# A change to a kernel

A Trainium2 kernel in Tile. Each change is traced through the code before it is run; then its result is given, and at the end why.

## The inputs

From the reference program:

~~~python
D_MODEL = 1024
BATCH = 1
SEQ = 2048
DEPTH = 1
DEC_BATCH = 8
DEC_SEQ = 1
PAST_LEN = 16384
PAGE_SIZE = 128
D_MIX = D_MODEL
D_A = D_MIX // 2
N_HEADS_A = 8
HEAD_DIM_A = D_A // N_HEADS_A
CHUNK = 128
N_HEADS_B = 8
QK_NOPE_DIM = 64
QK_ROPE_DIM = 32
V_HEAD_DIM = 64
D_B = N_HEADS_B * V_HEAD_DIM
Q_RANK = 384
KV_RANK = 256
D_IN = 2 * D_A + Q_RANK + KV_RANK + QK_ROPE_DIM
D_FF = 2816
CONV_W = 3
ROPE_THETA = 10000.0
EPS = 1e-6
Q_BLOCK = 128
ATTN_SCALE = (QK_NOPE_DIM + QK_ROPE_DIM) ** -0.5
kernel_name = 'hybrid_gmlp_mla_convffn_step'
_first_inputs = setup_inputs
_narrow_inputs = setup_inputs
~~~

The reference program's inputs, by name, type and shape:

~~~text
x_prompt: float32 [1, 2048, 1024]
x_sample: float32 [8, 1, 1024]
cache_kv_latent: float32 [1, 1280, 128, 256]
cache_k_rope: float32 [1, 1280, 128, 32]
state_ffn_conv: float32 [1, 8, 2, 5632]
page_table: int32 [8, 128]
g_mix: float32 [1, 1024]
w_in: float32 [1, 1024, 1696]
g_sgu: float32 [1, 512]
w_spatial: float32 [1, 8, 128, 128]
b_spatial: float32 [1, 8, 128]
g_q: float32 [1, 384]
w_uq: float32 [1, 384, 8, 96]
g_kv: float32 [1, 256]
w_uk: float32 [1, 256, 8, 64]
w_uv: float32 [1, 256, 8, 64]
g_out_a: float32 [1, 512]
g_out_b: float32 [1, 512]
w_out: float32 [1, 1024, 1024]
g_ffn: float32 [1, 1024]
w_up: float32 [1, 1024, 5632]
w_conv: float32 [1, 3, 5632]
b_conv: float32 [1, 5632]
w_down: float32 [1, 2816, 1024]
g_final: float32 [1024]
~~~

## The kernel

This version passes the check below. Parts that the changes do not touch are left out, as marked.

~~~python
from contextlib import ExitStack
import numpy as np
import concourse.bass as bass
import concourse.tile as tile
from concourse import mybir
F32 = mybir.dt.float32
F32R = mybir.dt.float32r
I32 = mybir.dt.int32
AF = mybir.ActivationFunctionType
ALU = mybir.AluOpType
AX = mybir.AxisListType
SPE = mybir.EngineType.SP
D = 1024
SEQ = 2048
# ... lines 15 to 21 left out
FF = 2816
NF = FF // 128
# ... lines 24 to 27 left out
NEG = -1.0e30
# ... lines 29 to 34 left out
TA = 7
# ... lines 36 to 39 left out
T4, T5, T6 = 5, 3, 6
G_MIX, G_Q, G_KV, G_OUT, G_FFN, G_FIN, W_CONV, B_CONV, B_SP = 0, 8, 11, 13, 21, 29, 37, 169, 213
N_GAIN = 221
SWAP = [(i + RD // 2) % RD for i in range(RD)]
def build(tc, A):
    nc = tc.nc
    pe, dve, act, pool = nc.tensor, nc.vector, nc.scalar, nc.gpsimd
    PSUM, DRAM = bass.MemoryType.PSUM, bass.MemoryType.DRAM
    def f(ap):
        return ap.bitcast(F32)
# ... lines 50 to 56 left out
    def mkpool(stack, name, bufs, space=None):
        kw = {} if space is None else {"space": space}
        return stack.enter_context(tc.tile_pool(name=name, bufs=bufs, reuse_waits="tile", **kw))
# ... lines 60 to 67 left out
    def copy(out, in_):
        act.activation(out, in_, AF.Copy)
    top = ExitStack()
    const = top.enter_context(tc.tile_pool(name="const", bufs=1))
# ... lines 72 to 86 left out
    epst = const.tile([128, 1], F32, name="epst")
# ... lines 88 to 91 left out
    def g(base, k):
        return gn[:, base + k:base + k + 1]
# ... lines 94 to 100 left out
    def split_to(hi, lo, src, lo_eng=None):
        copy(hi, src)
        (lo_eng or dve).tensor_sub(lo, src, f(hi))
# ... lines 104 to 107 left out
        act.activation(out, ps, AF.Sqrt, scale=1.0 / n, bias=epst[:, 0:1])
        dve.reciprocal(out, out)
    kv = mkpool(top, "kv", 1)
    def kslot(shape, name, dt=F32):
        return kv.tile(shape, dt, tag="k", bufs=6, name=name)
    def qslot(shape, name, dt=F32):
        return kv.tile(shape, dt, tag="q", bufs=2, name=name)
# ... lines 115 to 128 left out
    with ExitStack() as B:
        wp = mkpool(B, "b_w", 1)
        sb = mkpool(B, "b_s", 2)
# ... lines 132 to 134 left out
        CB = 256
# ... lines 136 to 234 left out
        def samples_q():
# ... lines 236 to 245 left out
            hs = hsx
# ... lines 247 to 263 left out
                t = sb.tile([NS, 512], F32, tag="t1", bufs=1, name="s_t")
# ... lines 265 to 302 left out
            qn = sb.tile([NS, 512], F32, tag="s1", name="s_qn")
# ... lines 304 to 307 left out
            qr = sb.tile([NS, 2, H, RD], F32, tag="s1", name="s_qr")
# ... lines 309 to 337 left out
        def s2(c):
# ... lines 339 to 356 left out
            def rope():
                p1 = pair(wq, 3, 4, cqh, cql)
                t1 = sb.tile([128, 2, CB], F32, tag="t1", bufs=1, name="t1")
                dve.tensor_mul(t1, p1, cs[:, 0, :].unsqueeze(1).to_broadcast([128, 2, CB]))
                t2 = sb.tile([128, 2, CB], F32, tag="t2", bufs=1, name="t2")
# ... lines 362 to 393 left out
        def take(it, n=1):
            for _ in range(n):
                if next(it, 0) == 0:
                    return
# ... lines 398 to 526 left out
    st = {"wait": 0.0, "done": False, "pool": mkpool(smp, "s_pg", SL), "slots": SL, "per": PA}
    def sample_stream():
# ... lines 529 to 534 left out
        pos = {"page": 0, "stage": 0}
        held = {"n": 0}
        def slot(shape, name):
            return st["pool"].tile(shape, F32, tag="pg", bufs=st["slots"], name=name)
        def plan():
# ... lines 540 to 544 left out
            if pos["page"] == NPG:
                pos["page"], pos["stage"] = 0, pos["stage"] + 1
# ... lines 547 to 551 left out
        def load_wx():
            k = 8 - left.pop()
# ... lines 554 to 556 left out
        def pump():
            while held["n"] < st["slots"]:
                if not pending:
# ... lines 560 to 563 left out
                    pending.extend((u, queue[-1][1], b) for b in range(4))
                (s, kind, p0, n), got, b = pending.pop(0)
# ... lines 566 to 580 left out
        def units(s, kind):
            done = 0
            while done < NPG:
# ... lines 584 to 587 left out
                (s_, kind_, p0, n), cts = queue.pop(0)
                assert (s_, kind_) == (s, kind) and len(cts) == 4
# ... lines 590 to 603 left out
        for s in range(2):
# ... lines 605 to 610 left out
            for unit in units(s, 0):
# ... lines 612 to 616 left out
                ps = sps.tile([128, 512], F32, tag="sc", name="sc")
                for m in range(9):
                    for b in range(4):
                        bb = 4 * s + b
                        o = ps[32 * b:32 * b + 32, 0:N]
# ... lines 622 to 627 left out
                dve.tensor_scalar(out=S[:, p0 * 32:p0 * 32 + N], in0=ps[:, 0:N], scalar1=1.0, scalar2=tops[:, j - 1:j] if j else NEG,
                                  op0=ALU.mult, op1=ALU.max, accum_out=tops[:, j:j + 1])
# ... lines 630 to 632 left out
            ps = sps.tile([128, 512], F32, tag="sc", name="scn")
            for b in range(4):
                bb = 4 * s + b
                o = ps[32 * b:32 * b + 32, 0:1]
# ... lines 637 to 642 left out
            for b in range(4):
                dve.tensor_copy(S[32 * b:32 * b + 8, 4096:4097], ps[32 * b:32 * b + 8, 0:1])
# ... lines 645 to 660 left out
            act.activation(nm, p2[:, 0:1], AF.Copy, scale=-SCALE)
            lsums = sc_p.tile([128, 8], F32, tag="lss", bufs=1, name="lsums")
            for j in range(8):
                e = S[:, j * 512:j * 512 + 512 + (j == 7)]
                act.activation(e, e, AF.Exp, scale=SCALE, bias=nm[:, 0:1], accum_out=lsums[:, j:j + 1])
                yield 1500
            lsum = sc_p.tile([128, 1], F32, tag="ls", name="ls")
            dve.tensor_reduce(lsum, lsums, AX.X, ALU.add)
            yield 8000
            p2 = yield from over_g(lsum, ALU.add)
# ... lines 671 to 684 left out
            def turned(p0):
# ... lines 686 to 688 left out
                copy(pT, pp[:, 0:128])
# ... lines 690 to 715 left out
            for b in range(4):
                dve.tensor_scalar(out=ol[32 * b:32 * b + 8, :], in0=po[32 * b:32 * b + 8, 0:256],
                                  scalar1=rd[32 * b:32 * b + 8, 0:1], scalar2=None, op0=ALU.mult)
# ... lines 719 to 723 left out
            copy(olT.rearrange("p a b h -> p (a b h)"), pp[:, 0:256])
# ... lines 725 to 731 left out
            copy(o_all[:, :, 4 * s:4 * s + 4], pp[0:64, 0:32].rearrange("p (h b) -> p h b", h=H))
# ... lines 733 to 740 left out
        dve.tensor_reduce(ss, sq.rearrange("p k t -> p t k"), AX.X, ALU.add)
# ... lines 742 to 744 left out
        dve.tensor_scalar(out=ss, in0=pp[:, 0:NS], scalar1=1.0 / DA, scalar2=EPS, op0=ALU.mult, op1=ALU.add)
        pool.tensor_tensor(out=ss, in0=ss, in1=mhalf[:, 0:1].to_broadcast([128, NS]), op=ALU.pow)
        for k in range(4):
            dve.scalar_tensor_tensor(out=mixs[:, 4 + k, :], in0=ob[:, k, :], scalar=g(G_OUT, 4 + k), in1=ss, op0=ALU.mult, op1=ALU.mult)
        yield 4000
        pp = [sps.tile([128, 512], F32, tag="sc", name="xo"), spo.tile([128, 512], F32, tag="po", name="xo1")]
        for k in range(8):
            w = wx.pop(0)
# ... lines 753 to 767 left out
        aq.dma_start(out=r2_sp[:, SEQ:TOK].rearrange("a t -> t a"), in_=ss)
# ... lines 769 to 773 left out
        copy(a, p)
        aq.dma_start(out=x2_sp[:, SEQ:TOK].rearrange("(k p) t -> p k t", p=128), in_=a)
    stream = sample_stream()
    def step():
        try:
            return next(stream)
# ... lines 780 to 795 left out
    def load_k(h, r):
        kt[h, r] = t = kslot([96, 2, 512], "k", F32R)
        cs = slice(r * 512, r * 512 + 512)
# ... lines 799 to 802 left out
    def load_q(ui):
# ... lines 804 to 809 left out
        cs = slice(c * 512, c * 512 + 512)
# ... lines 811 to 814 left out
    with ExitStack() as Ax:
        wp = mkpool(Ax, "a_w", 1)
        sb = mkpool(Ax, "a_s", 2)
        pm = mkpool(Ax, "a_pm", 3, PSUM)
        pg = mkpool(Ax, "a_pq", 2, PSUM)
# ... lines 820 to 826 left out
        def tile_h(i):
            t, = XA.pop(i)
            hh = sb.tile([128, 8, 128], F32R, tag="hh", name="hh")
            hl = sb.tile([128, 8, 128], F32R, tag="hl", name="hl")
            split_to(hh, hl, t)
            HA[i] = (hh, hl)
        def split_wa(n, k, raw):
            for a in range(2):
                hi, lo = (wa[i][n][k + a] for i in range(2))
                act.activation(hi, raw[:, a, :], AF.Copy, scale=g(G_MIX, k + a))
                dve.scalar_tensor_tensor(out=lo, in0=raw[:, a, :], scalar=g(G_MIX, k + a), in1=f(hi), op0=ALU.mult, op1=ALU.subtract)
        load_rc(0)
        load_rc(1)
        load_xa(1, sb.tile([128, 8, 128], F32, tag="wr", name="xa"))
# ... lines 841 to 849 left out
        def load_ws():
# ... lines 851 to 854 left out
            split_to(ws[0], ws[1], raw)
        lws = load_ws()
        next(lws)
        def rms1(src, n, parts, sqt, eng=dve):
            ss = sb.tile([128, 1], F32, tag="ss", bufs=4, name="ss")
            act.activation(sqt, src, AF.Square, accum_out=ss[0:parts, :])
# ... lines 861 to 871 left out
        def samples_a():
# ... lines 873 to 877 left out
            v = act_in(1, sb.tile([NS, 512], F32, tag="gv", name="sv"))
            t = sb.tile([NS, 512], F32, tag="gv", name="st")
            r = rms1(v, 512, NS, sq_tile()[0:NS, :], pool)
            yield
            act.activation(v, v, AF.Copy, scale=r)
# ... lines 883 to 891 left out
            act.activation(u, u, AF.Copy, scale=r)
# ... lines 893 to 895 left out
        def gate(c, us, vh, vl):
            mix = sb.tile([128, 2, 512], F32, tag="wr", name="mix")
            for h4 in range(2):
                p = pg.tile([128, 4, 2, 64], F32, tag="g", name="gp")
                for i in range(4):
                    h = h4 * 4 + i
                    hd = slice(h * 64, h * 64 + 64)
                    mm3(p[:, i], [(ws[0][:, h, :], ws[1][:, h, :], vh[:, :, hd], vl[:, :, hd])])
                for i in range(4):
                    h = h4 * 4 + i
                    hd = slice(h * 64, h * 64 + 64)
                    dve.scalar_tensor_tensor(out=mix[:, :, hd], in0=p[:, i], scalar=g(B_SP, h), in1=us[:, :, hd], op0=ALU.add, op1=ALU.mult)
            for tt in range(2):
                r = rms1(mix[:, tt, :], 512, 128, sq_tile())
                dve.scalar_tensor_tensor(out=mix[:, tt, :], in0=mix[:, tt, :], scalar=r, in1=gs[:, 1, :], op0=ALU.mult, op1=ALU.mult)
            return mix
        def finish(c, mix):
            todo = []
            for tt in range(2):
# ... lines 915 to 918 left out
                copy(a, p)
# ... lines 920 to 925 left out
        for i in range(16):
            c, tt = divmod(i, 2)
            hh, hl = HA.pop(i)
            if i == 15:
                for it in (load_k(0, 0), load_q(0), load_k(0, 1), load_q(1)):
                    for _ in it:
# ... lines 932 to 937 left out
            if i == 1:
                next(lws, 0)
# ... lines 940 to 943 left out
            for j in (0, 1) if i == 0 else (i,) if i > 1 else ():
                p = pm.tile([128, 512], F32, tag="mm", name="pu")
                proj_a(p, *(HA[1] if j == 1 else (hh, hl)), 0)
                act.activation(us[:, j % 2, :], p, AF.Gelu, scale=RC[j][:, 0:1])
            p = pm.tile([128, 512], F32, tag="mm", name="pv")
            proj_a(p, hh, hl, 1)
            gv = sb.tile([128, 512], F32, tag="gv", name="gv")
            act.activation(gv, p, AF.Gelu, scale=RC[i][:, 0:1])
            r = rms1(gv, 512, 128, sq_tile())
            dve.scalar_tensor_tensor(out=gv, in0=gv, scalar=r, in1=gs[:, 0, :], op0=ALU.mult, op1=ALU.mult)
            split_to(vh[:, tt, :], vl[:, tt, :], gv, pool)
# ... lines 955 to 962 left out
            if i == 15:
# ... lines 964 to 966 left out
                next(su)
        mixed = (7, gate(*done))
        next(su)
        next(su)
# ... lines 971 to 974 left out
        next(su, 0)
    Wo = ExitStack()
    w0 = mkpool(Wo, "o_w0", 1)
    WO_AHEAD = 3
# ... lines 979 to 985 left out
    def load_o(ci):
        cols = slice(ci * CP, ci * CP + CP)
# ... lines 988 to 999 left out
    def split_a(ci, eng):
        hi, lo = MA[ci]
        copy(hi, f(lo))
# ... lines 1003 to 1012 left out
    def norm_scale(ci, rp, R):
# ... lines 1014 to 1016 left out
        for k in range(4):
            dve.scalar_tensor_tensor(out=o[:, k, :], in0=o[:, k, :], scalar=g(G_OUT, 4 + k), in1=R, op0=ALU.mult, op1=ALU.mult)
    def norm_split(ci, tiles, eng):
        o, rd = OR.pop(ci)
        MB[ci] = tiles
        copy(tiles[0], o)
# ... lines 1023 to 1025 left out
    with ExitStack() as At:
        sb = mkpool(At, "t_s", 2)
        psS = mkpool(At, "t_pS", 2, PSUM)
        psT = mkpool(At, "t_pT", 2, PSUM)
        psO = mkpool(At, "t_pO", 2, PSUM)
# ... lines 1031 to 1036 left out
        dve.tensor_scalar(out=mask[:, 384:512], in0=mask[:, 384:512], scalar1=NEG, scalar2=None, op0=ALU.mult)
# ... lines 1038 to 1048 left out
        def load_wo_ahead():
            for k in range(WO_AHEAD):
# ... lines 1051 to 1054 left out
                split_to(wo[0][k], wo[1][k], raw, pool)
# ... lines 1056 to 1058 left out
        def load_some(n):
            while n and jobs:
                if next(jobs[0], 0) == 0:
                    jobs.pop(0)
                else:
                    n -= 1
        def load_next(fn, h, rs):
            if h < H:
                jobs.extend(fn(h, r) for r in rs)
        def scores(ui, h, c, qb, r):
# ... lines 1069 to 1074 left out
            qs = slice(qb * 128, qb * 128 + 128)
# ... lines 1076 to 1080 left out
            init = d["mx"][:, qb, r - 1:r] if r else NEG
            if r < c:
                dve.tensor_scalar(out=s, in0=p, scalar1=1.0, scalar2=init, op0=ALU.mult, op1=ALU.max, accum_out=m)
            else:
                dve.tensor_tensor_reduce(out=s[:, 0:n], in0=p[:, 0:n], in1=mask[:, 512 - n:512], scale=1.0, scalar=init,
                                         op0=ALU.add, op1=ALU.max, accum_out=m)
                pool.tensor_scalar(out=d["nm"][:, qb:qb + 1], in0=m, scalar1=-SCALE, scalar2=None, op0=ALU.mult)
            d["S"][qb, r] = s
            fill(n * 3 / 2.4)
        def expo(ui, h, c, qb, r):
# ... lines 1091 to 1093 left out
            act.activation(s, s, AF.Exp, scale=SCALE, bias=d["nm"][:, qb:qb + 1], accum_out=d["ls"][:, qb, r:r + 1])
# ... lines 1095 to 1097 left out
        def tran(ui, h, c, kb, spare):
            d = U[ui]
            q0, o, n = span(c, kb)
            ks = slice(kb % 4 * 128, kb % 4 * 128 + 128)
# ... lines 1102 to 1106 left out
            split_to(ph[:, 0:n], pl[:, 0:n], p[:, 0:n])
            d["p", kb] = ph, pl
        def prod(ui, h, c, kb):
            d = U[ui]
            q0, o, n = span(c, kb)
            ph, pl = d.pop(("p", kb))
            if kb == 0:
                d["O"] = psO.tile([128, 512], F32, tag="o", name="o")
            v = vt[h, kb // 4][:, kb % 4, :]
            mm(d["O"][:, o:512], v, ph[:, 0:n], kb == 0, False)
            mm(d["O"][:, o:512], v, pl[:, 0:n], False, kb == 4 * c + 3)
            fill(n * 4 / 2.4)
        def out(ui):
            d = U.pop(ui)
# ... lines 1121 to 1123 left out
            copy(t, O[64:128, :])
            dve.tensor_add(t, t, O[0:64, :])
            dve.tensor_reduce(den[:, c, 4 * h:4 * h + 4], d["ls"][:, :, 0:c + 1], AX.X, ALU.add)
# ... lines 1127 to 1134 left out
        def first_norm(ci):
# ... lines 1136 to 1147 left out
            act.activation(R, rp[:, 0:CP], AF.Sqrt, scale=1.0 / DA, bias=epst[:, 0:1])
# ... lines 1149 to 1152 left out
            for k in range(4):
                dve.scalar_tensor_tensor(out=o[:, k, :], in0=o[:, k, :], scalar=g(G_OUT, 4 + k), in1=R, op0=ALU.mult, op1=ALU.mult)
                yield
            OR.pop(ci)
            MB[ci] = hi, lo = [qslot([128, 4, CP], f"mb{i}", F32R) for i in range(2)]
            for k in range(4):
                copy(hi[:, k, :], o[:, k, :])
# ... lines 1160 to 1163 left out
        jobs.extend(load_v(0, r) for r in range(4))
        load_some(99)
        for i in range(NT + DONE + int(DN)):
            if 0 <= i - PROD < NT:
                prod(*keys[i - PROD])
# ... lines 1169 to 1174 left out
            if 0 <= i - 2 < NT:
                ui, h, c, qb, r = rows[i - 2]
                if qb == 3 and r == c:
# ... lines 1178 to 1181 left out
                    elif c:
# ... lines 1183 to 1196 left out
            if i == 14:
                p = psT.tile([128, 512], F32, tag="t", name="spt")
                u = SU.pop()
                for k in range(4):
                    pe.transpose(p[:, k * NS:(k + 1) * NS], u[:, k * 128:(k + 1) * 128], ident[0:NS, 0:NS])
                copy(mixs[:, 0:4, :], p[:, 0:32].rearrange("p (k t) -> p k t", k=4))
            if i in (NT + 1, NT + 2, NT + 3):
                load_wo(WO_AHEAD + i - NT - 1)
            if i == NT + int(T0):
                load_o(seq[0])
            if i == NT + 10:
                load_a(seq[0], (w0.tile([128, 4, CP], F32R, tag="raw", bufs=1, name="ma0"), kslot([128, 4, CP], "ma1", F32R)))
            if i == NT + 20:
                split_a(seq[0], pool)
            if i >= NT + int(T1):
                next(chores, 0)
# ... lines 1213 to 1219 stand in the diff
    GATE, VAL, TMP, wts, later, dlater = {}, {}, {}, {}, [], []
    at = {"g": 0, "v": 0, "w": 0, "dl": 0, "ds": 0}
    def load_g():
        q = at["g"]
        at["g"] += 1
        if q < NU:
            GATE[q] = qslot([128, 8, 128], "graw")
            (sp if q else gq).dma_start(out=GATE[q], in_=A["w_up"][q % NF, 0])
    def load_v():
# ... lines 1229 to 1233 left out
            return
        q, a = divmod(at["v"], 2)
        at["v"] += 1
        if q < NU:
            VAL[2 * q + a] = t = sb.tile([128, 4, 128], F32, tag="vr", bufs=3, name="vraw")
            sp.dma_start(out=t, in_=A["w_up"][q % NF, 1, :, 4 * a:4 * a + 4, :])
    def form(src):
# ... lines 1241 to 1246 stand in the diff
        at["w"] += 1
        if q == NU:
            at["w"] = i
# ... lines 1250 to 1272 stand in the diff
                later.append(load_v)
        if j == 6:
            if q:
                later.append(load_v)
            else:
                later.append(load_g)
    def load_d():
        i = at["dl"]
        at["dl"] += 1
        if i < 4 * NU // 2:
            p, m = divmod(i, 4)
            fi = 2 * p % NF
            DR[i] = t = sb.tile([128, 2, 2, 128], F32, tag="dr", bufs=2, name="draw")
            sp.dma_start(out=t.rearrange("p j m n -> p j (m n)"),
                         in_=A["w_down"][fi * 128:(fi + 2) * 128, m * 256:m * 256 + 256].rearrange("(j p) n -> p j n", p=128))
    def split_d():
        i = at["ds"]
        at["ds"] += 1
        if i < 4 * NU // 2:
            if i % (2 * NF) == 2 * NF - 2 or i == 4 * NU // 2 - 1:
                w = kslot([128, 2, 2, 2, 128], "wd", F32R)
                hi, lo = w[:, 0], w[:, 1]
            else:
                hi, lo = (sb.tile([128, 2, 2, 128], F32R, tag=t, name=t) for t in ("wdh", "wdl"))
            split_to(hi, lo, DR.pop(i), pool)
            wts["d", i] = hi, lo
            dlater.append(load_d)
# ... lines 1300 to 1306 left out
    with ExitStack() as Po:
        wp = mkpool(Po, "o_w", 1)
        sb = mkpool(Po, "o_s", 2)
        pm = mkpool(Po, "o_pm", 4, PSUM)
        pg = mkpool(Po, "o_pg", 2, PSUM)
        for i in range(2):
            wo[i].extend(wp.tile([128, 1024], F32R, name=f"wo{i}_{k}") for k in range(WO_AHEAD, 8))
        def split_wo(k):
            split_to(wo[0][k], wo[1][k], raws.pop(k))
# ... lines 1316 to 1328 left out
        def gemm(p, ci, m, ks):
            ms = slice(m * 128, m * 128 + 128)
# ... lines 1331 to 1360 left out
        def tail(ci):
            cols = slice(ci * CP, ci * CP + CP)
            gq.dma_start(out=x2_cols(ci), in_=XT.pop(ci))
            yield
            rp = pg.tile([128, 512], F32, tag="g", name="rp2")
            mm(rp[:, 0:CP], ones, ACC.pop(ci), True, True)
# ... lines 1367 to 1377 left out
        ps = [pm.tile([128, 512], F32, tag="mm", name="op0") for m in range(4)]
        for k in range(8):
            if 1 < k < 8 - WO_AHEAD:
                split_wo(k + WO_AHEAD)
            for m in range(4):
                gemm(ps[m], seq[0], m, [k])
        denom(len(units) - 1, pg.tile([128, 512], F32, tag="g", name="dT"))
        for m in range(4):
            evac(ps[m], seq[0], m)
        for j, ci in enumerate(seq):
            for m in range(8):
# ... lines 1389 to 1392 left out
                if m == 1 and j > 0:
                    done = tail(seq[j - 1])
                    next(done)
# ... lines 1396 to 1408 left out
                if m in (2, 3) and j > 0:
                    next(done)
                if m == 4 and 0 < j < 7:
                    load_x(seq[j + 1])
                if m == int(T4) and j < 7:
                    split_a(seq[j + 1], pool)
                    norm_j(j + 1)
                    if j < 6:
                        load_o(seq[j + 2])
    Wo.close()
    st["per"] = PF
# ... lines 1420 to 1426 stand in the diff
            hm = BL[b][1]
            return (0, hm), (hm, hm)
        def parts(b):
            return ends(b) if b == NB - 1 else ((0, 512),)
        slots, held = [f"h{i}" for i in range(14)], {}
        def load_h2(b):
            c0, hm = BL[b]
            H, raws = {}, {}
            old = held.copy()
            held.clear()
            h2[b] = H
            def src(k0, nk, h):
                return x2_sp[k0 * 128:(k0 + nk) * 128, c0 + h * hm:c0 + h * hm + hm].rearrange("(k p) t -> p k t", p=128)
            def new(n, dt):
                tag = slots.pop(0)
                return sb.tile([128, 4, 260], dt, tag=tag, bufs=1, name=n), tag
            def raw(n, k=slice(0, 4)):
                if n not in raws:
                    raws[n] = new("r" + n, F32)
                return raws[n][0][:, k, 0:hm]
            def b22(k):
                return xs[k // 2][:, k % 2]
            def load_r():
                R = sb.tile([128, 520], F32, tag="R", bufs=1, name="R")
                gq.dma_start(out=R[:, 0:2 * hm], in_=r2_sp[0, c0:c0 + 2 * hm].partition_broadcast(128))
                return R
            def scale(out, x, k, h):
                dve.scalar_tensor_tensor(out=out, in0=x, scalar=g(G_FFN, k), in1=R[:, h * hm:h * hm + hm], op0=ALU.mult, op1=ALU.mult)
            def whole(n):
                return [(slice(0, 4), raw(n))] if n != "B22" else [(slice(2 * i, 2 * i + 2), xs[i]) for i in range(2)]
            def hi(n):
                pair = [new(n + "h", F32R), new(n + "l", F32R)]
                H[n], held[n] = [t for t, _ in pair], [t for _, t in pair]
                for ks, x in whole(n):
                    act.activation(H[n][0][:, ks, 0:hm], x, AF.Copy)
            def lo(n, eng):
                for ks, x in whole(n):
                    eng.tensor_sub(H[n][1][:, ks, 0:hm], x, f(H[n][0][:, ks, 0:hm]))
                if n != "B22":
                    slots.append(raws.pop(n)[1])
            def free(n):
                slots.extend(old[n])
# ... lines 1469 to 1474 left out
            def temps():
                t = [sb.tile([128, 520], F32, tag=t, bufs=3, name="xk") for t in ("gh", "gl")]
                return [t[:, 0:2 * hm].rearrange("p (k t) -> p k t", k=2) for t in t]
            if b == 0:
# ... lines 1479 to 1483 left out
                for k in range(4):
                    scale(raw("B11", k), x[k][:, 0:hm], k, 0)
                    scale(raw("T3", k), x[k][:, hm:2 * hm], k, 1)
# ... lines 1487 to 1491 left out
                for k in range(4):
                    scale(b22(k), x[4 + k][:, hm:2 * hm], 4 + k, 1)
                sub("T2", "B22", "T1", dve)
                hi("T2")
                for k in range(4):
                    scale(raw("B21", k), x[4 + k][:, 0:hm], 4 + k, 0)
# ... lines 1498 to 1505 left out
            sp.dma_start(out=raw("B11"), in_=src(0, 4, 0))
# ... lines 1507 to 1511 left out
            sp.dma_start(out=raw("B21"), in_=src(4, 4, 0))
            yield
            free("T3")
            sp.dma_start(out=raw("T3"), in_=src(0, 4, 1))
            yield
            free("T1")
            for k in range(4):
                scale(raw("B11", k), raw("B11", k), k, 0)
# ... lines 1520 to 1522 left out
            for i in range(2):
                sp.dma_start(out=xs[i], in_=src(4 + 2 * i, 2, 1))
            for k in range(4):
                scale(raw("B21", k), raw("B21", k), 4 + k, 0)
            yield
            free("B22")
            for k in range(4):
                scale(raw("T3", k), raw("T3", k), k, 1)
# ... lines 1531 to 1534 left out
            for k in range(4):
                scale(b22(k), b22(k), 4 + k, 1)
# ... lines 1537 to 1558 left out
            lo("B22", pool)
            yield
        def load_y(b):
            c0, hm = BL[b]
            for m in range(8):
                m = (m + 4 * (b == 0)) % 8
                t = sb.tile([128, 520], F32, tag=f"y{m}", bufs=1, name=f"y{m}")
                (gq if b == 0 and m > 3 else sp).dma_start(out=t[:, 0:2 * hm], in_=x2_sp[m * 128:(m + 1) * 128, c0:c0 + 2 * hm])
# ... lines 1567 to 1598 stand in the diff
                    y = Y[b][m][:, o:o + nn]
                    dve.tensor_add(y, y, p[:, 0:nn])
                    fill(6 * nn / 2.4)
                if m % 2:
                    dlater.append(split_d)
# ... lines 1604 to 1617 stand in the diff
                m = i % 8
# ... lines 1619 to 1624 stand in the diff
                dve.tensor_add(y, y, ps.pop(m))
                sp.dma_start(out=x3_sp[m * 128:(m + 1) * 128, BL[b][0]:BL[b][0] + 512], in_=y)
                if m % 2 and m != 5:
                    split_d()
                    while dlater:
                        dlater.pop(0)()
                yield
        def late():
# ... lines 1633 to 1637 left out
            for o in range(0, 1536, 512):
                cols = slice(o, o + 512)
# ... lines 1640 to 1655 left out
                act.activation(acc, p, AF.Sqrt, scale=1.0 / D, bias=epst[:, 0:1])
# ... lines 1657 to 1660 left out
                for m in range(8):
                    dve.scalar_tensor_tensor(out=t, in0=t, scalar=g(G_FIN, m), in1=acc, op0=ALU.mult, op1=ALU.mult)
# ... lines 1663 to 1666 left out
                    yield
        def last_pieces(gts):
            b = NB - 1
            acc = sb.tile([128, 260], F32, tag="c0", bufs=2, name="facc")
            acc2 = sb.tile([128, 520], F32, tag="gh", bufs=3, name="facc2")
            ACC[:] = [acc, acc2]
            todo = [(o, nn, m) for o, nn in ends(b) for m in range(8)]
            ps, sqs, late = {}, [], []
# ... lines 1675 to 1686 stand in the diff
                    y = Y[b][m][:, o:o + nn]
                    acc = ACC[0][:, 0:nn]
                    dve.tensor_add(y, y, ps.pop(i - LAG)[:, 0:nn])
                    if o:
                        sq = wide("fsq")
                        act.activation(sq[:, 0:nn], y, AF.Square)
                        sqs.append(sq)
                        if m == 0:
# ... lines 1695 to 1700 left out
                    elif m == 0:
                        act.activation(acc, y, AF.Square)
                    elif m % 2:
                        if m > 3:
                            dve.tensor_add(acc2[:, 0:nn], acc2[:, 0:nn], late.pop()[:, 0:nn])
# ... lines 1706 to 1709 left out
                        elif m > 1:
# ... lines 1711 to 1716 left out
        def root(h):
            o, nn = ends(NB - 1)[h]
            if h == 0:
                t = sb.tile([128, 520], F32, tag="gl", bufs=3, name="fR")
                for i, (a, n) in enumerate(ends(NB - 1)):
# ... lines 1722 to 1725 left out
            else:
                p = SQ.pop()
            R = FR[h]
            act.activation(R, p[:, 0:nn], AF.Sqrt, scale=1.0 / D, bias=epst[:, 0:1])
# ... lines 1730 to 1734 left out
        def scale(h, m, eng, q):
            o, nn = ends(NB - 1)[h]
            c0 = BL[NB - 1][0] + o
            y = Y[NB - 1][m][:, o:o + nn]
            if eng is pool:
                pool.tensor_mul(y, y, FR[h])
                act.activation(y, y, AF.Copy, scale=g(G_FIN, m))
            else:
                dve.scalar_tensor_tensor(out=y, in0=y, scalar=g(G_FIN, m), in1=FR[h], op0=ALU.mult, op1=ALU.mult)
            q.dma_start(out=A["o_y"][m * 128:(m + 1) * 128, c0:c0 + nn], in_=y)
        def scale_pool(h, m, q):
            o, nn = ends(NB - 1)[h]
            c0 = BL[NB - 1][0] + o
            y = Y[NB - 1][m][:, o:o + nn]
            pool.tensor_mul(y, y, FR[h])
            yield
            act.activation(y, y, AF.Copy, scale=g(G_FIN, m))
            q.dma_start(out=A["o_y"][m * 128:(m + 1) * 128, c0:c0 + nn], in_=y)
        def take(it, n):
            for _ in range(n):
                if next(it, 0) == 0:
                    return
# ... lines 1757 to 1773 stand in the diff
                    fn()
                while at["w"] <= 7 * q + j + AHEAD and at["w"] < 7 * NU:
                    split_w()
                take(it, PIECES[odd][j])
                take(side, 1)
# ... lines 1779 to 1816 stand in the diff
            p = pd.tile([128, 512], F32, tag="d", name="rp3")
            R = X0[3][:, 688:688 + CP]
            mm(p[:, 0:CP], ones, ACC3, True, True)
            act.activation(R, p[:, 0:CP], AF.Sqrt, scale=1.0 / D, bias=epst[:, 0:1])
            yield
            yield
            dve.reciprocal(R, R)
            yield
            gq.dma_start(out=r2_sp[:, ci * CP:ci * CP + CP], in_=R[0:1, :])
        ACC3 = ACC.pop(seq[-1])
        h2, ACC, FR, SQ = {}, [], {}, []
        Y = {b: {} for b in range(NB)}
        none = iter(())
# ... lines 1830 to 1833 left out
        hs = load_h2(0)
        side = last_stat()
        take(hs, 3)
        take(side, 99)
        for _ in range(3):
            split_w()
        take(hs, 99)
# ... lines 1841 to 1843 left out
        it, side, slow = none, none, none
        for b in range(NB):
            if b == NB - 1:
                state = st["pool"].tile([128, 2 * NF, 3, NS], F32, tag="pg", bufs=st["slots"], name="state")
                sp.dma_start(out=state[:, :, 0:2, :], in_=A["state"])
                slow = late()
            for fi in range(NF):
                hs = none
                if fi == NF - 1 and b < NB - 1:
# ... lines 1853 to 1871 stand in the diff
                take(it, 99)
# ... lines 1873 to 1888 stand in the diff
                take(it, 1)
            take(r0, 9)
            take(it, 99)
            for m in DA0:
                scale(0, m, dve, sp)
            half = [scale_pool(0, m, sp) for m in range(8) if m not in DA0 + DA1]
            for t in half:
                next(t)
            r1 = root(1)
            take(r1, 1)
            for t in half:
                next(t, 0)
            take(r1, 99)
            for m in DA1:
                scale(0, m, dve, sp)
            for m in range(8):
                scale(1, m, pool if m in DA2 else dve, aq if m % 2 else sp)
    smp.close()
    top.close()
OUTS = {
    "o_y": [D, TOK], "o_plat": [KVR, SEQ], "o_pkr": [RD, SEQ], "o_pconv": [128, 2 * NF, 2],
    "o_slat": [NS, KVR], "o_skr": [NS, RD], "o_sv": [NS, DA], "o_sconv": [128, 2 * NF, 2, NS],
}
def rope_tables(pos):
    half = RD // 2
    inv = np.float32(10000.0) ** (-np.arange(half, dtype=np.float32) / half)
    ang = pos.astype(np.float32)[:, None] * inv
    c, s = np.cos(ang), np.sin(ang)
    return np.concatenate([c, c], 1), np.concatenate([-s, s], 1)
def arrange(i):
# ... lines 1919 to 1936 left out
    wu = i["w_up"][0].reshape(8, 128, 2, NF, 128)
# ... lines 1938 to 1950 left out
    co, si = rope_tables(np.arange(SEQ))
# ... lines 1952 to 1963 left out
    a["state"] = c(i["state_ffn_conv"][0].reshape(NS, 2, 2 * NF, 128).transpose(3, 2, 1, 0))
    return a
def kernel(**inputs):
# ... lines 1967 to 1979 left out
    conv = lambda t: c(t.transpose(*range(2, t.ndim), 1, 0))
    pconv = c(r["o_pconv"].transpose(2, 1, 0).reshape(1, 1, 2, 2 * FF))
    sconv = c(r["o_sconv"].transpose(3, 2, 1, 0).reshape(1, NS, 2, 2 * FF))
    return (
        c(y[:, :SEQ].T)[None],
        c(y[:, SEQ:].T)[:, None],
# ... lines 1986 to 1993 left out
~~~

## The check

Each version is built for the chip and then run in the instruction-level simulator with its race detector on. The run must end, and the outputs must be finite and agree with the reference within bounds. A version can fail by a data race, a semaphore race, a deadlock, NaN or inf, wrong values, a read of memory that it has not written, or a refusal by the build. The simulator fills memory that was never written with NaN and refuses most reads of bytes that still belong to an earlier tile. Tile gives a tile its slot at its first write; tiles of one tag take their slots in the order in which the code first writes them, while other ready work may be reordered; a deadlock over slots is found when the kernel is built.

## Change 1, to the kernel above

~~~diff
--- before.py
+++ after.py
@@ -1213,7 +1213,7 @@
             if i >= 200:
                 next(ahead, 0)
     FORMS = ("B11", "T2", "B21", "T3", "T1", "T4", "B22")
-    PIECES = ((0, 0, 1, 1, 1, 0, 0), (1, 1, 1, 1, 1, 0, 0))
+    PIECES = ((0, 0, 0, 0, 1, 1, 1), (1, 1, 1, 1, 1, 0, 0))
     BL = [(0, 256), (512, 256), (1024, 256), (1536, 260)]
     NB, AHEAD = len(BL), 5
     NU = NB * NF
@@ -1241,6 +1241,11 @@
         w = kslot([128, 2, 4, 128], "wu", F32R)
         split_to(w[:, 0], w[:, 1], src, pool)
         return w
+    def sums(A11, A21, A22):
+        for i in (1, 2):
+            TMP[i] = sb.tile([128, 4, 128], F32, tag=f"t{i}", bufs=1, name=f"t{i}")
+        dve.tensor_add(TMP[1], A21, A22)
+        dve.tensor_sub(TMP[2], TMP[1], A11)
     def split_w():
         i = at["w"]
         q, j = divmod(i, 7)
@@ -1250,23 +1255,22 @@
             return
         A11, A12 = GATE[q][:, 0:4], GATE[q][:, 4:8]
         A21, A22 = VAL[2 * q], VAL[2 * q + 1]
+        if j in (0, 2):
+            src = (A11, A12)[j // 2]
+        elif j == 1:
+            if not q:
+                sums(A11, A21, A22)
+            src = TMP[2]
+        else:
+            src = (A21, TMP[1], A22, TMP[2])[j - 3]
+        wts[i] = form(src)
+        if j == 0 and not i:
+            return
         if j == 0:
-            src = A11
-        elif j == 1:
-            TMP[1] = sb.tile([128, 4, 128], F32, tag="t1", bufs=1, name="t1")
-            TMP[2] = sb.tile([128, 4, 128], F32, tag="t2", bufs=1, name="t2")
-            dve.tensor_add(TMP[1], A21, A22)
-            dve.tensor_sub(TMP[2], TMP[1], A11)
-            src = TMP[2]
-        elif j == 2:
-            src = A12
-        elif j == 3:
+            sums(A11, A21, A22)
+        if j == 2:
             pool.tensor_sub(A21, A11, A21)
             pool.tensor_sub(TMP[2], A12, TMP[2])
-            src = A21
-        else:
-            src = (TMP[1], A22, TMP[2])[j - 4]
-        wts[i] = form(src)
         if j == 4:
             later.append(load_g)
             if q:
@@ -1420,7 +1424,7 @@
     with ExitStack() as Fx:
         one = mkpool(Fx, "f_1", 1)
         sb = mkpool(Fx, "f_s", 2)
-        pu = mkpool(Fx, "f_pu", 1, PSUM)
+        pu = mkpool(Fx, "f_pu", 4, PSUM)
         pd = mkpool(Fx, "f_pd", 2, PSUM)
         halo = one.tile([128, 2 * NF, 2], F32, name="halo")
         def ends(b):
@@ -1567,32 +1571,32 @@
                 Y[b][m] = t
                 if m % 2:
                     yield
-        def conv(b, fi, gv, p, o, m):
-            npr = min(m, max(0, SEQ - BL[b][0] - o))
-            ix = gv * NF + fi
-            w = [g(W_CONV, j * 2 * NF + ix) for j in range(3)]
+        def prompt(b, o, m):
+            return min(m, max(0, SEQ - BL[b][0] - o))
+        def conv_init(b, fi, gv, p, o, m):
+            npr, ix = prompt(b, o, m), gv * NF + fi
             c = sb.tile([128, 260], F32, tag=f"c{gv}", bufs=2, name=f"c{gv}")
             act.activation(p[:, 0:2], halo[:, ix, :], AF.Copy)
-            act.activation(c[:, 0:m], p[:, 2:2 + m], AF.Identity, scale=w[2], bias=g(B_CONV, ix))
+            act.activation(c[:, 0:m], p[:, 2:2 + m], AF.Identity, scale=g(W_CONV, 4 * NF + ix), bias=g(B_CONV, ix))
             act.activation(halo[:, ix, :], p[:, npr:npr + 2], AF.Copy)
-            for j in (1, 0):
-                dve.scalar_tensor_tensor(out=c[:, 0:npr], in0=p[:, j:j + npr], scalar=w[j], in1=c[:, 0:npr], op0=ALU.mult, op1=ALU.add)
             if m > npr:
                 act.activation(state[:, ix, 2, :], p[:, 2 + npr:2 + m], AF.Copy)
+            return c
+        def taps(b, fi, gv, p, c, o, m):
+            npr, ix = prompt(b, o, m), gv * NF + fi
+            for j in (1, 0):
+                dve.scalar_tensor_tensor(out=c[:, 0:npr], in0=p[:, j:j + npr], scalar=g(W_CONV, j * 2 * NF + ix), in1=c[:, 0:npr], op0=ALU.mult, op1=ALU.add)
+            if m > npr:
                 for j in range(2):
-                    dve.scalar_tensor_tensor(out=c[:, npr:m], in0=state[:, ix, j, :], scalar=w[j], in1=c[:, npr:m], op0=ALU.mult, op1=ALU.add)
-            return c
-        def glu(cg, cv, gt, o, m):
-            act.activation(cg[:, 0:m], cg[:, 0:m], AF.Silu)
-            dve.tensor_mul(cv[:, 0:m], cg[:, 0:m], cv[:, 0:m])
-            yield
-            split_to(gt[0][:, o:o + m], gt[1][:, o:o + m], cv[:, 0:m])
+                    dve.scalar_tensor_tensor(out=c[:, npr:m], in0=state[:, ix, j, :], scalar=g(W_CONV, j * 2 * NF + ix), in1=c[:, npr:m], op0=ALU.mult, op1=ALU.add)
         def wd(b, fi, m):
             (hi, lo) = wts["d", 4 * ((b * NF + fi) // 2) + m // 2]
             return lambda j: (hi[:, j, m % 2, :], lo[:, j, m % 2, :])
         def pieces(b, fi, gts):
             for m in range(8):
                 w = wd(b, fi, m)
+                if m == 0:
+                    gts = [G[i] for i in gts]
                 for o, nn in parts(b):
                     p = pd.tile([128, 512], F32, tag="d", name="dp")
                     mm3(p[:, 0:nn], [(*w(j), gt[0][:, o:o + nn], gt[1][:, o:o + nn]) for j, gt in enumerate(gts)])
@@ -1604,14 +1608,14 @@
                 yield
         def wide(name):
             return st["pool"].tile([128, 520], F32, tag="pg", bufs=st["slots"], name=name)
-        BANKS = ("d", "ua", "d", "ub", "ue", "uc")
+        BANKS = ("d", "u", "d", "u", "u", "u")
         def bank(i):
             t = BANKS[i % 6]
             return (pd if t == "d" else pu).tile([128, 512], F32, tag=t, name="lp")
         def ending(b, gts):
             ps = {}
             def part(m, j):
-                w, gt = wd(b, NF - 2, m)(j), gts[j]
+                w, gt = wd(b, NF - 2, m)(j), G[gts[j]]
                 mm3(ps[m], [(*w, gt[0][:, 0:512], gt[1][:, 0:512])], j == 0, j == 1)
                 fill(3 * 512 / 2.4)
             for i in (0, 1, 2, 3, 4, 8, 9, 5, 10, 11, 12, 13, 6, 14, 7, 15):
@@ -1619,6 +1623,7 @@
                 if i < 8:
                     ps[m] = bank(m)
                     part(m, 0)
+                    flush()
                     continue
                 part(m, 1)
                 y = Y[b][m][:, 0:512]
@@ -1675,12 +1680,13 @@
             LAG = 4
             def part(i, j):
                 o, nn, m = todo[i]
-                w, gt = wd(b, NF - 2, m)(j), gts[j]
+                w, gt = wd(b, NF - 2, m)(j), G[gts[j]]
                 mm3(ps[i][:, 0:nn], [(*w, gt[0][:, o:o + nn], gt[1][:, o:o + nn])], j == 0, j == 1)
             for i in range(16 + LAG):
                 if i < 16:
                     ps[i] = bank(i)
                     part(i, 0)
+                    flush()
                 if i >= LAG:
                     o, nn, m = todo[i - LAG]
                     part(i - LAG, 1)
@@ -1757,17 +1763,33 @@
         def run(it):
             for _ in it:
                 pass
+        G, defer = {}, {}
+        pos = {"t": 0}
+        def flush():
+            for fn in defer.pop(pos["t"], ()):
+                fn()
+            pos["t"] += 1
         def up(b, fi, it, side, slow, hs):
             hm, H, q = BL[b][1], h2[b], b * NF + fi
             odd, ps = fi % 2, {}
-            def prod(j, name):
+            pos["t"] = 7 * q
+            def at_slot(j, *fns):
+                defer.setdefault(7 * q + j, []).extend(fns)
+            def bank_u(j):
+                ps[j] = pu.tile([128, 512], F32, tag="u", name="up")
+            def prod(j):
                 w, (xh, xl) = wts.pop(7 * q + j), H[FORMS[j]]
-                ps[name] = p = pu.tile([128, 512], F32, tag="u" + name, name="up")
+                if j == 4:
+                    bank_u(5)
+                if j != 5:
+                    bank_u(j)
+                p = ps[j]
                 for k in range(4):
                     mm3(p[:, 2:2 + hm], [(w[:, 0, k, :], w[:, 1, k, :], xh[:, k, 0:hm], xl[:, k, 0:hm])], k == 0, k == 3)
                     fill(3 * hm / 2.4)
                 return p[:, 2:2 + hm]
             def rest(j):
+                flush()
                 todo, later[:] = later[:], []
                 dtodo, dlater[:] = dlater[:], []
                 for fn in todo + dtodo:
@@ -1779,38 +1801,55 @@
                 take(slow, 1)
                 take(hs, 1)
             s1, u2, u3 = (sb.tile([128, 260], F32, tag=t, bufs=1, name=t)[:, 0:hm] for t in ("s1", "u2", "u3"))
-            copy(s1, prod(0, "a"))
+            c = {}
+            def init(gv, h, j):
+                c[gv, h] = conv_init(b, fi, gv, ps[j], h * hm, hm)
+            def tap(gv, h, j):
+                taps(b, fi, gv, ps[j], c[gv, h], h * hm, hm)
+            def silu(h):
+                x = c[0, h][:, 0:hm]
+                act.activation(x, x, AF.Silu)
+            def gmul(h):
+                x = c[1, h][:, 0:hm]
+                dve.tensor_mul(x, c[0, h][:, 0:hm], x)
+            def ghi(h):
+                if not h:
+                    G[q] = [sb.tile([128, 520], F32R, tag=t, bufs=3, name=t) for t in ("gh", "gl")]
+                copy(G[q][0][:, h * hm:h * hm + hm], c[1, h][:, 0:hm])
+            def glo(h):
+                o = slice(h * hm, h * hm + hm)
+                dve.tensor_sub(G[q][1][:, o], c[1, h][:, 0:hm], f(G[q][0][:, o]))
+            def add(out, a, p):
+                dve.tensor_add(out, a, p)
+            copy(s1, prod(0))
             rest(0)
-            dve.tensor_add(u2, s1, prod(1, "b"))
+            add(u2, s1, prod(1))
             rest(1)
-            p = prod(2, "a")
-            dve.tensor_add(p, s1, p)
-            cg = conv(b, fi, 0, ps["a"], 0, hm)
+            p = prod(2)
+            add(p, s1, p)
+            at_slot(2, lambda: init(0, 0, 2))
+            at_slot(3, lambda: tap(0, 0, 2))
             rest(2)
-            dve.tensor_add(u3, u2, prod(3, "b"))
+            add(u3, u2, prod(3))
             rest(3)
-            p = prod(4, "c")
-            dve.tensor_add(u2, u2, p)
-            dve.tensor_add(p, u3, p)
+            p = prod(4)
+            add(u2, u2, p)
+            add(p, u3, p)
             rest(4)
-            p = prod(5, "b")
-            dve.tensor_add(p, u3, p)
-            cv = conv(b, fi, 1, ps["b"], 0, hm)
+            p = prod(5)
+            add(p, u3, p)
+            at_slot(5, lambda: silu(0), lambda: init(1, 0, 5))
+            at_slot(6, lambda: init(1, 1, 4), lambda: tap(1, 0, 5), lambda: tap(1, 1, 4))
+            rest(5)
+            p3 = prod(6)
+            at_slot(7, lambda: add(p3, u2, p3), lambda: init(0, 1, 6), lambda: gmul(0))
+            at_slot(8, lambda: ghi(0), lambda: tap(0, 1, 6))
+            at_slot(9, lambda: glo(0), lambda: silu(1))
+            at_slot(10, lambda: gmul(1), lambda: ghi(1))
+            at_slot(11, lambda: glo(1))
+            rest(6)
             if odd:
                 take(it, 99)
-            gt = [sb.tile([128, 520], F32R, tag=t, bufs=3, name=t) for t in ("gh", "gl")]
-            run(glu(cg, cv, gt, 0, hm))
-            cv = conv(b, fi, 1, ps["c"], hm, hm)
-            rest(5)
-            p = prod(6, "e")
-            dve.tensor_add(p, u2, p)
-            cg = conv(b, fi, 0, ps["e"], hm, hm)
-            last = glu(cg, cv, gt, hm, hm)
-            next(last)
-            if not (b == NB - 1 and fi == NF - 1):
-                run(last)
-            rest(6)
-            return gt, last
         def last_stat():
             yield
             ci = seq[-1]
@@ -1853,19 +1892,18 @@
                     if b == NB - 2:
                         drain()
                     hs = load_h2(b + 1)
-                gt, last = up(b, fi, it, side, slow if fi else none, hs)
+                up(b, fi, it, side, slow if fi else none, hs)
                 if b == 0 and fi == 0:
                     split_d()
                     split_d()
                 if fi == 0 and b > 0:
                     take(load_y(b), 99)
-                if fi % 2 == 0:
-                    before = gt
-                elif fi < NF - 1:
-                    it = pieces(b, fi - 1, (before, gt))
+                last2 = b * NF + fi - 1, b * NF + fi
+                if fi % 2:
+                    it = pieces(b, fi - 1, last2) if fi < NF - 1 else none
             split_d()
             if b < NB - 1:
-                it = ending(b, (before, gt))
+                it = ending(b, last2)
                 for _ in range(8):
                     take(it, 1)
                     take(hs, 1)
@@ -1873,16 +1911,15 @@
                 take(hs, 99)
                 it = none
                 continue
+            split_d()
+            assert next(slow, 0) == 0
+            it = last_pieces(last2)
+            act.activation(sb.tile([128, 1], F32, tag="tw", bufs=1, name="tw"), epst, AF.Sqrt)
+            take(it, 4)
             sp.dma_start(out=A["o_pconv"], in_=halo)
             sp.dma_start(out=A["o_sconv"][:, :, 0, :], in_=state[:, :, 1, :])
             sp.dma_start(out=A["o_sconv"][:, :, 1, :], in_=state[:, :, 2, :])
-            split_d()
-            assert next(slow, 0) == 0
-            it = last_pieces((before, gt))
-            act.activation(sb.tile([128, 1], F32, tag="tw", bufs=1, name="tw"), epst, AF.Sqrt)
-            take(it, int(T6))
-            run(last)
-            take(it, int(TA))
+            take(it, int(T6) + int(TA) - 4)
             r0 = root(0)
             for _ in range(4):
                 take(r0, 1)
~~~

### Trace

1. The hunks, in order.
 - `PIECES` even row moves its three takes from j=2,3,4 to j=4,5,6.
 - `sums` is new: it writes `TMP[1]`, `TMP[2]` (tags t1, t2, one buffer each).
 - `split_w` calls `sums` at j=0 (at j=1 for q=0) and does the pool subtractions at j=2 instead of j=3.
 - `pu` goes from one buffer of four tags to four of tag "u".
 - `conv` splits into `conv_init` and `taps`; `glu` goes.
 - `pieces`, `ending` and `last_pieces` take unit numbers and look up `G`; the last two also call `flush`.
 - `BANKS` uses "u".
 - `up` defers work through `defer`, `pos["t"]`, `flush`.
 - The driver passes `last2`, and the halo and state output DMAs move after `take(it, 4)`.

2. Weights. For q≥1, j=0 forms A11, then writes TMP1=A21+A22 and TMP2=TMP1-A11. j=1 forms TMP2. j=2 forms A12, then `pool.tensor_sub(A21, A11, A21)` and TMP2=A12-TMP2. j=3..6 pick A21, TMP1, A22, TMP2. Is anything overwritten before its last read? A21 is read by `sums` at j=0 and overwritten at j=2; the old TMP2 is formed at j=1. For q=0 `sums` runs at j=1, and the `not i` return skips only the tail that j=0 does not need. The values match the old ones.

3. Buffers of t1 and t2: the previous q's TMP1 is last read at j=4 and TMP2 at j=6, both before the next j=0. `VAL[2*q+1]` was already fetched at j=0 by the unchanged line, so no new key is needed; `sums` merely consumes the DMA's data earlier, and Tile orders that read after the DMA.

4. The slot clock. `pos["t"] = 7 * q` at the start of `up`; each of seven `rest` calls flushes one slot, so it ends at 7q+7. The next `up` sets the same number. Slots 7..11 of unit q therefore run in `rest(0)`..`rest(4)` of unit q+1. Registrations: slots 2 and 3 before `rest(2)`, 5 and 6 before `rest(5)`, 7 to 11 before `rest(6)`. None is registered after its flush.

5. Do the lambdas capture names that change? `p` is rebound, but they use `ps[j]`, `c`, `p3`, `u2`, all local to one call. `add(p3, u2, p3)` reads old u2 (one buffer) in the next unit's `rest(0)`; the new u2 is first written by `add(u2, s1, prod(1))`, after that. Old s1 ends at `prod(2)` and u3 at `prod(5)`. The old data is intact.

6. PSUM "u", four banks of 2 KiB, with pd's two: six as before. Live ranges in code order: 0 ends at its copy, 1 at its add, 2 at slot 3, 3 at its add, 4 and 5 at slot 6, 6 at slot 8. At `prod(6)` tiles 4, 5, 6 are live; at the next `prod(1)` tiles 6 and 1. The peak is three. `bank_u(5)` is called before `bank_u(4)`, but the first write of tile 4 comes first. Even under rotation by call order, each tile's slot predecessor (four back) ends earlier in the code. No cycle.

7. Convolution order. For gv=0, `init(0,0,2)` at slot 2 precedes `init(0,1,6)` at slot 7; for gv=1, `init(1,0,5)` at slot 5 precedes `init(1,1,4)` at slot 6. Each copies halo into p[:,0:2] and then updates halo, so the carry passes from half 0 to half 1. For b=3, h=1: npr=min(260, 2048-1536-260)=252, halo takes p[:,252:254] and state takes p[:,254:262], 8 columns. Tap j=2 uses index 4*NF+ix, equal to the old w[2]. The deferred adds still take one PSUM operand and one SBUF operand, so the two-PSUM-input rule in the Trainium skill's PSUM page is kept.

8. Elementwise chain: tap(0,0) slot 3, silu(0) slot 5, tap(1,0) slot 6, gmul(0) slot 7, ghi(0) 8, glo(0) 9. Second half: tap(1,1) slot 6, init(0,1) slot 7, tap 8, silu 9, gmul and ghi 10, glo 11. Every read follows its write. For c0 (two buffers), at slot 7 c[0,0] and c[0,1] are live; at slot 9 c[0,1] and the new c[0,0]. For c1, c[1,0] ends at slot 9 and c[1,1] at 11, before the next c[1,0] at slot 12. Two suffice.

9. Do `pieces` read G too early? G[q] is complete at slot 11, the next unit's `rest(4)`. The even row first takes at j=4, and `rest` flushes before it takes; the lookup is inside the generator at m=0. Totals 3+5=8. For gh and gl with three buffers: at slot 1 of the odd unit the pair being consumed and one new G are live, three; the next G comes after the pieces have finished.

10. Down weights. m=1 at even j=5 queues `split_d`, run in `rest(6)`, giving chunk 4p+2. m=3 at odd j=0 queues 4p+3, run in `rest(1)`. m=4 at odd j=1 needs 4p+2; m=6 at j=3 needs 4p+3. Both exist. The odd row is unchanged, so chunk loads at the block end keep their places.

11. `ending`. part(i,0) for i=0..4 gives five flushes, slots 7..11, before item 8 runs part(0,1), the first reader of the last G. part(m,0) reads the previous unit's G, finished in the last `rest(4)`. Tile u6 ends at the second flush, when one other u bank is in use. Later at most three u banks are live: 1, 3, 4, then 3, 4, 5. `load_h2`'s temps in gh share with G20 and G21: three at most once the earlier pair ends. The exact call of those temps is in lines left out.

12. `last_pieces`. LAG=4: at i=4 part(4,0) and the fifth flush precede part(0,1). At i=5 u banks 1, 3, 4, 5 are live, exactly four; i=7 has 3, 4, 5, 7. facc is first written at i=4 or later, after slot 10 freed c[0,1]; facc2 and fR join G20 and G21, three. The halo DMA after `take(it, 4)` follows slot 7's last halo write, since the first flush comes right after part(0,0). Takes 4+9=13 equal 6+7.

13. Are names `G` or `pos` taken elsewhere in `build`? The `pos` of `sample_stream` is its own local; printed lines show no other. Any use of an old "ua" tag in omitted lines cannot be seen.

14. Weighing: no step left a fault. The riskiest new access is the last unit's G read in `ending`, closed by the five `flush()` calls ahead of `part(m, 1)`; next is u2 in the deferred add, closed by `rest(0)` preceding the new u2 write. The forecast is that the check is met, with the residue in slot limits at block ends.

Verdict before the run: it passes the check (chance of passing: 83 in 100).

### Result

The version passed the check. It also gave the right result on a Trainium2 chip.

## Why change 1 passed

A near version deadlocked:

~~~text
DeadlockException: Deadlock detected!
Tile up_18593 (needed by I-18594, InstMatmult from kernel.py::61) is waiting for a slot of tag 'u' of pool 'f_pu' (bufs=1); all of that tag's slots are held by up_18566.
Tile wu_18628 (needed by I-18629, InstActivation from kernel.py::69) is waiting for a slot of tag 'k' of pool 'kv' (bufs=6); all of that tag's slots are held by wu_18402, wu_18447, wu_18470, wu_18563, wu_18586, wu_18609.
Tile graw_18709 (needed by I-18710, InstDMACopy from kernel.py::55) is waiting for a slot of tag 'q' of pool 'kv' (bufs=2); all of that tag's slots are held by graw_18468, graw_18584.
[cut]
~~~

From that version to this one:

~~~diff
--- before.py
+++ after.py
@@ -1425,5 +1425,5 @@
         one = mkpool(Fx, "f_1", 1)
         sb = mkpool(Fx, "f_s", 2)
-        pu = mkpool(Fx, "f_pu", 1, PSUM)
+        pu = mkpool(Fx, "f_pu", 4, PSUM)
         pd = mkpool(Fx, "f_pd", 2, PSUM)
         halo = one.tile([128, 2 * NF, 2], F32, name="halo")
@@ -1912,12 +1912,13 @@
                 it = none
                 continue
-            sp.dma_start(out=A["o_pconv"], in_=halo)
-            sp.dma_start(out=A["o_sconv"][:, :, 0, :], in_=state[:, :, 1, :])
-            sp.dma_start(out=A["o_sconv"][:, :, 1, :], in_=state[:, :, 2, :])
             split_d()
             assert next(slow, 0) == 0
             it = last_pieces(last2)
             act.activation(sb.tile([128, 1], F32, tag="tw", bufs=1, name="tw"), epst, AF.Sqrt)
-            take(it, int(T6) + int(TA))
+            take(it, 4)
+            sp.dma_start(out=A["o_pconv"], in_=halo)
+            sp.dma_start(out=A["o_sconv"][:, :, 0, :], in_=state[:, :, 1, :])
+            sp.dma_start(out=A["o_sconv"][:, :, 1, :], in_=state[:, :, 2, :])
+            take(it, int(T6) + int(TA) - 4)
             r0 = root(0)
             for _ in range(4):
~~~

The place that could most easily break is the PSUM tag "u". After the change a tile outlives its product: tile 2 is read by `at_slot(3, lambda: tap(0, 0, 2))`, flushed in `rest(3)`, after `prod(3)` has asked for the next tile. Tile 4 is read by `init(1, 1, 4)`, which needs the `halo` that `init(1, 0, 5)` writes from tile 5, so tiles 4 and 5 must be held together. In code order at most three are live (4, 5, 6 at `prod(6)`), and four in `last_pieces`, where banks 1, 3, 4, 5 overlap. `pu = mkpool(Fx, "f_pu", 4, PSUM)` covers both.

The near version kept 1 there. Its message says `up_18593` waits for tag 'u' (bufs=1), held by `up_18566`. The ids make them likely tiles 3 and 2 of a unit; the message does not say. The waits on 'k' and 'q' likely follow, since weights stay held behind the stuck matmul. The 4-and-5 dependency would block one slot too, since the code writes tile 4 before tile 5. The rule, from the message and the code: a tag needs as many slots as tiles that must be live together.

The trace in hindsight. Step 6 decided it: the peak of three in `up` recounts, and step 12's four banks in `last_pieces` do too. The pass settles the doubt of step 11 about `load_h2`'s temporaries and of step 13 about old tag names, both of which rested on left-out lines. Step 14 named the G read as the riskiest access; it is closed as stated, but the near version's run shows that the bank count was the tight place, and step 6 had closed it. The repair also moves the halo and state DMAs behind `take(it, 4)`: by the code, the near version issued them ahead of the last unit's slot 7, whose `init(0, 1, 6)` writes `halo` and `state`, a second fault that the deadlock at build hid and that step 12 had checked.

To carry over. When reads of a PSUM tile are deferred past later products of the same tag, count the tiles live together in code order, including reads that depend on a later tile, against the pool's buffers.
